# A change to a kernel

A Trainium2 kernel in raw Bass. Each change is traced through the code before it is run; then its result is given, and at the end why.

## The inputs

From the reference program:

~~~python
D_MODEL = 1024
BATCH = 1
SEQ = 256
DEPTH = 2
N_MEM = 256
CONV_WIDTH = D_MODEL
CONV_KERNEL = 31
DIFF_HEADS = 8
DIFF_HEAD_DIM = D_MODEL // DIFF_HEADS // 2
ATTN_WIDTH = DIFF_HEADS * 2 * DIFF_HEAD_DIM
IN_COLS = 2 * CONV_WIDTH + 3 * ATTN_WIDTH + 2 * D_MODEL
Q_BLOCK = 128
ROPE_THETA = 10000.0
X_HEADS = 4
X_HEAD_DIM = D_MODEL // X_HEADS
N_GROUPS = 4
EXPERTS_PER_GROUP = 8
N_EXPERTS = N_GROUPS * EXPERTS_PER_GROUP
TOP_K = 2
EXPERT_FF = D_MODEL // 2
MOE_BLOCK = 128
RMS_EPS = 1e-6
LN_EPS = 1e-5
kernel_name = 'hybrid_conformer_diffattn_hmoe_encoder'
_drawn_inputs = setup_inputs
def setup_inputs(seed: int = 0) -> dict:
    key = jax.random.key(seed)
    ks = iter(jax.random.split(key, 40))
    def w(shape, fan_in):
        return jax.random.normal(next(ks), shape, jnp.float32) * (fan_in ** -0.5)
    def gain(shape):
        return 1.0 + 0.02 * jax.random.normal(next(ks), shape, jnp.float32)
    def small(shape, s):
        return s * jax.random.normal(next(ks), shape, jnp.float32)
    L, D = DEPTH, D_MODEL
    return {
        'x': jax.random.normal(next(ks), (BATCH, SEQ, D), jnp.float32),
        'mem': jax.random.normal(next(ks), (BATCH, N_MEM, D), jnp.float32),
        'positions': jnp.broadcast_to(jnp.arange(SEQ, dtype=jnp.int32), (BATCH, SEQ)),
        'norm_mix_g': gain((L, D)),
        'w_in': w((L, D, IN_COLS), D),
        'conv_dw': w((L, CONV_KERNEL, CONV_WIDTH), CONV_KERNEL),
        'conv_db': small((L, CONV_WIDTH), 0.02),
        'conv_ln_g': gain((L, CONV_WIDTH)),
        'conv_ln_b': small((L, CONV_WIDTH), 0.02),
        'w_conv_out': w((L, CONV_WIDTH, D), CONV_WIDTH),
        'lam_q1': small((L, DIFF_HEAD_DIM), 0.1),
        'lam_k1': small((L, DIFF_HEAD_DIM), 0.1),
        'lam_q2': small((L, DIFF_HEAD_DIM), 0.1),
        'lam_k2': small((L, DIFF_HEAD_DIM), 0.1),
        'subln_g': gain((L, 2 * DIFF_HEAD_DIM)),
        'w_attn_out': w((L, ATTN_WIDTH, D), ATTN_WIDTH),
        'w_out': w((L, D, D), D),
        'norm_mem_g': gain((L, D)),
        'norm_x_g': gain((L, D)),
        'w_xq': w((L, D, D), D),
        'w_xkv': w((L, D, 2 * D), D),
        'w_xo': w((L, D, D), D),
        'norm_ffn_g': gain((L, D)),
        'w_group': w((L, D, N_GROUPS), D),
        'b_group': small((L, N_GROUPS), 0.01),
        'w_router': w((L, D, N_EXPERTS), D),
        'b_router': small((L, N_EXPERTS), 0.01),
        'w1': w((L, N_EXPERTS, D, EXPERT_FF), D),
        'w3': w((L, N_EXPERTS, D, EXPERT_FF), D),
        'w2': w((L, N_EXPERTS, EXPERT_FF, D), EXPERT_FF),
        'final_norm_g': gain((D,)),
    }
def setup_inputs(seed=0):
    import zlib
    import numpy as np
    out = dict(_drawn_inputs(seed))
    spreads = {}
    factors = {'norm_x_g': 5.616, 'b_group': 3.303, 'final_norm_g': 2.925}
    for name, (base, spread) in spreads.items():
        noise = np.random.default_rng([zlib.crc32(name.encode()), seed]).standard_normal(out[name].shape)
        drawn = base * np.exp(spread * noise) if base else spread * noise
        out[name] = __import__('jax').numpy.asarray(drawn.astype(out[name].dtype))
    for name, factor in factors.items():
        out[name] = (out[name] * factor).astype(out[name].dtype)
    return out
~~~

## The kernel

This version passes the check below. Parts that the changes do not touch are left out, as marked.

~~~python
import math
from contextlib import ExitStack
import numpy as np
import concourse.bass as bass
from concourse import mybir
P = 128
F32 = mybir.dt.float32
F32R = mybir.dt.float32r
I32 = mybir.dt.int32
ALU = mybir.AluOpType
ACT = mybir.ActivationFunctionType
AX = mybir.AxisListType
LAYERS = 2
T = 256
TT = T // P
D = 1024
DC = D // P
# ... lines 18 to 22 left out
GROUPS = 4
PER_GROUP = 8
EXPERTS = GROUPS * PER_GROUP
FF = D // 2
FC = FF // P
SLAB = 512
RING = 6
PAIRS = EXPERTS // 2
CAP = 32
MAX_PASSES = T // CAP
HALVES = D // SLAB
R_LNG, R_LNB, R_MIX, R_MEM, R_X, R_FFN = range(6)
ROWS = 6
NR = GROUPS + EXPERTS
K_WR = DC * ROWS
K_RB = K_WR + DC * NR
K_SUB = K_RB + NR
K_LAM = K_SUB + 1
K_XG = K_LAM + 1
NPK = K_XG + DC
# ... lines 43 to 46 left out
C_IOTA = C_MEAN + P
# ... lines 48 to 66 left out
SLABS = ["xk0", "a0", "g0", "a1", "g1", "q0", "q1", "k0", "k1", "v0", "v1", "gc0", "gc1", "ga0", "ga1",
         "xk1", "ao0", "ao1", "co0", "co1", "wo0", "wo1", "xv0", "xv1", "xq0", "xq1", "xo0", "xo1"]
# ... lines 69 to 76 left out
BANKS = 8
# ... lines 78 to 80 left out
EARLY_JOBS = (["xk.0", "xk.1"] + pairs("nm") + pairs("wf") + ["a.0", "a.1", "g.0", "g.1", "a.2", "a.3", "g.2", "g.3"]
              + pairs("f.0") + ["q.0"] + pairs("f.1") + ["q.1", "q.2", "y.0", "y.1", "q.3", "y.2", "y.3", "k.0", "k.1", "k.2"]
              + pairs("ct") + ["k.3"] + pairs("v."))
JOBS = list(EARLY_JOBS)
for _j in range(ATTN_STEPS // 2):
# ... lines 86 to 92 stand in the diff
        banks = (0, 1, 2, 3, 4, 6, 7) if job in EARLY_JOBS else (0, 1) if job.startswith("gate") else (0, 1, 2, 3)
        b = min(banks, key=lambda x: at[x])
        at[b] = n
        used[b] += 1
# ... lines 97 to 103 stand in the diff
        for j in range(4):
            at[f"{kind}.{j}"] = QUARTERS * SLABS.index(f"{kind}{j // 2}") + (1, 3)[j % 2]
    for kind in ("a", "g", "v", "xv", "wo", "xo"):
        for j in range(4):
            at[f"{kind}.{j}"] = QUARTERS * SLABS.index(f"{kind}{j // 2}") + 3
# ... lines 109 to 112 left out
def bank(job):
    return WHERE[job][0]
def turn(job):
    return WHERE[job][1]
# ... lines 117 to 121 left out
class Chain:
# ... lines 123 to 128 left out
    def after(self, n):
        self.eng.wait_ge(self.sem, n)
    def link(self, ins):
        self.after(self.note(ins))
# ... lines 133 to 171 left out
def encoder(nc, consts, x, mem, positions, norm_mix_g, w_in, conv_dw, conv_db, conv_ln_g, conv_ln_b, w_conv_out,
# ... lines 173 to 175 left out
    with ExitStack() as ctx:
# ... lines 177 to 183 left out
        uT = sb("uT", [P, DC, T])
# ... lines 185 to 192 left out
        small = sb("small", [P, 224])
        npass_i = sb("npass_i", [P, 1], I32)
        ps = ctx.enter_context(nc.psum_tensor("ps", [P, 8, SLAB], F32))
# ... lines 196 to 205 left out
        u_s = o_s = m_s = x_s = xo_s = (xsplit[:, 2], xsplit[:, 3])
# ... lines 207 to 230 left out
        uN = rows(6)
# ... lines 232 to 236 left out
        iota = cst[:, C_IOTA:C_IOTA + CAP]
        par = cur[:, 0:K_WR].rearrange("p (c r) -> p c r", c=DC)
        wr = cur[:, K_WR:K_RB].rearrange("p (c n) -> p c n", c=DC)
# ... lines 240 to 242 left out
        expert_gain = cur[:, K_XG:NPK]
# ... lines 244 to 260 left out
        nmx = small[:, 0:32].rearrange("p (s c) -> p s c", s=ATTN_STEPS)
        sm = small[:, 32:64].rearrange("p (s c) -> p s c", s=ATTN_STEPS)
        ssq = small[:, 66:82]
        ss = small[:, 82:84]
        xnm = small[:, 84:92].rearrange("p (s c) -> p s c", s=XHEADS)
        xsm = small[:, 92:100].rearrange("p (s c) -> p s c", s=XHEADS)
        cnt1 = small[:, 100:101]
        thr7 = small[:, 101:108]
        mss = small[:, 112:114]
# ... lines 270 to 275 stand in the diff
        def rt(*shape):
            n = int(np.prod(shape))
            a = rbuf[:, roff[0]:roff[0] + n]
# ... lines 279 to 284 left out
        logit = rt(TT, NR)
# ... lines 286 to 303 left out
        tok_w = rt(TT, EXPERTS)
        tok_w2 = rt(TT, EXPERTS)
        picked = rt(TT, EXPERTS)
        rank = rt(TT, EXPERTS)
        roff[0] = 0
        rbuf = big[:, 3, :]
        sel = rt(TT, 2, CAP)
        spread = rt(TT, 2, 2, CAP)
        xe = rt(DC, 2 * CAP)
        up_t = rt(FC, 2, CAP)
        rbuf = big[:, 4, :]
        roff[0] = 0
        y_sb = rt(SLAB)
        scat = rt(2, T)
        up_sb = rt(SLAB)
        silu_t = rt(FC, 2, CAP)
# ... lines 320 to 336 left out
        sel_ready, spread_ready, xg_done, gt_done, xe_ready, scat_ready, up_half, up_done, up_out, upt_done, silu_ready, \
            upt_ready, y_done, y_out, added = (sem("moe_" + n) for n in (
                "select_ready", "spread_ready", "gathered", "spread_turned", "tokens_ready", "scatter_ready",
                "up_first_half", "up_done", "up_out", "up_turned", "silu_ready", "hidden_ready", "down_done", "down_out", "added"))
        fin_g, fin_ss, fin_var, fin_sq, fin_ch, fin_out, out_done = (sem("final_" + n) for n in (
            "gain_in", "squares", "variance", "root", "chain", "rows_ready", "stored"))
# ... lines 343 to 347 left out
        unread = [sum(WHERE[j][0] == b for j in UNFREED) for b in range(BANKS)]
        full = [layered(USED[b], f"bank_full_{b}") for b in range(BANKS)]
        free = [layered(USED[b] - unread[b], f"bank_free_{b}") for b in range(BANKS)]
        dch, ach = sem("vector_chain"), sem("scalar_chain")
        cur_ready = layered(2, "layer_params_ready")
        ups_used = layered(2, "layer_up_halves_used")
        w_hi, w_lo, w_used = (layered(NQ, "weights_" + n) for n in ("high", "low", "used"))
        hi_ready, lo_ready = layered(2 * DC + 4, "operand_high_ready"), layered(2 * DC + 4, "operand_low_ready")
# ... lines 356 to 362 stand in the diff
        ln_var, ln_root, ln_y = layered(1, "ln_variance"), layered(1, "ln_root"), layered(TT, "ln_scaled")
        qraw_ready, rope_full, rope_ready = (layered(8, n) for n in ("rope_raw_ready", "rope_turned", "rope_ready"))
# ... lines 365 to 370 left out
        o_var, o_root, o_norm = (layered(1, "subln_" + n) for n in ("variance", "root", "ready"))
        xk_ready, xv_ready, merged_ready, xq_ready = (layered(4, n) for n in (
            "xk_ready", "xv_ready", "merged_ready", "xq_ready"))
        h_ready = layered(8, "h_ready")
# ... lines 375 to 382 left out
        def slab_source(name, L):
            kind, half = name[:-1], int(name[-1])
# ... lines 385 to 411 left out
        def _(sp):
# ... lines 413 to 443 left out
            for L in range(LAYERS):
# ... lines 445 to 462 left out
                passes = sp.value_load(npass_i[0:1, 0:1], min_val=1, max_val=MAX_PASSES)
# ... lines 464 to 469 left out
            for s in range(TT):
                sp.wait_ge(fin_out, s + 1)
                sp.dma_start(out[0, s * P:(s + 1) * P, :], uN[:, s, :]).then_inc(out_done, 16)
            sp.wait_ge(out_done, 16 * TT)
        @block.gpsimd
        def _(pool):
# ... lines 476 to 485 left out
            for i in range(LAYERS):
                src = memT[:].rearrange("p c t -> p (c t)") if i == 0 else big[:, 1 + i, :]
                pool.dma_start(mem_t_dram[(i - 1) % LAYERS], src).then_inc(st_msto, 16)
# ... lines 489 to 521 left out
        def _(act):
# ... lines 523 to 525 left out
            for row, s in ((R_LNG, conv_ln_g), (R_LNB, conv_ln_b), (R_MIX, norm_mix_g), (R_MEM, norm_mem_g),
                           (R_X, norm_x_g), (R_FFN, norm_ffn_g)):
                act.dma_start(prow[row:row + 1], s.rearrange("(o l) d -> o l d", o=1)).then_inc(par_in, 16)
# ... lines 529 to 535 left out
            for s in range(TT):
                act.activation(uT[:, s * FC:(s + 1) * FC, :].rearrange("p c t -> p (c t)"), memN[:, s, :], ACT.Square,
                               accum_out=mss[:, s:s + 1]).then_inc(st_mss, 1)
# ... lines 539 to 543 left out
            act.activation(small[:, 108:112], small[:, 104:108], ACT.Exp).then_inc(st_exp, 1)
            u = act.alloc_register("act_unit")
            act.reg_mov(u, 0)
            def evac(job, dst, func=ACT.Copy, scale=1.0):
                b = bank(job)
                act.wait_ge(*due(full[b], turn(job)))
                src = ps[:, b, :]
                if len(dst.shape) == 3:
                    src = src.rearrange("p (c t) -> p c t", c=2)
                return act.activation(dst, src, func, scale=scale)
            act.wait_ge(x_in, 16)
            for L in range(LAYERS):
# ... lines 556 to 568 left out
                def squares(n):
                    for s in range(TT):
                        if n > 0:
                            act.wait_ge(*due(h_ready, 4 * (n - 1) + 3 + s))
                        act.activation(uN[:, s, :], h[:, s, :], ACT.Square,
                                       accum_out=ss[:, s:s + 1]).then_inc(n_ss, 1)
                    root(n)
                def root(n):
                    act.wait_ge(*due(n_var, n + 1))
                    act.activation(ss, ss, ACT.Sqrt).then_inc(n_root, 1)
                def scale_rows(n, tiles):
                    act.wait_ge(*due(n_inv, n + 1))
# ... lines 581 to 588 stand in the diff
                            ins = act.activation(dst[:, 2 * j + c, :], ps[:, b, c * T:(c + 1) * T], ACT.Copy,
                                                 scale=par[:, 2 * j + c, row:row + 1])
                            if c == 0:
                                ins.then_inc(n_turned, 1)
                            else:
                                ins.then_inc(free[b], 1)
                def turned_high(kind, dst, row):
                    for j in range(4):
                        b = bank(f"{kind}{j}")
                        act.wait_ge(*due(full[b], turn(f"{kind}{j}")))
                        for c in range(2):
                            act.activation(dst[0][:, 2 * j + c, :], ps[:, b, c * T:(c + 1) * T], ACT.Copy,
                                           scale=par[:, 2 * j + c, row:row + 1]).then_inc(hi_ready, 1)
                def out(job, dst, ready, n, func=ACT.Copy, scale=1.0):
# ... lines 603 to 606 left out
                    act.sem_inc(free[bank(job)], 1)
# ... lines 608 to 615 left out
                else:
                    act.wait_ge(added, act.snap(u))
                    act.activation(uN[:, 1, :], h_sum(1), ACT.Square, accum_out=ss[:, 1:2]).then_inc(n_ss, 1)
                    act.wait_ge(row_taken, L)
                    act.activation(uN[:, 0, :], h[:, 0, :], ACT.Square, accum_out=ss[:, 0:1]).then_inc(n_ss, 1)
# ... lines 621 to 628 left out
                act.wait_ge(*due(cur_ready, 1))
                turned_high("nm", u_s, R_MIX)
                for j in range(4):
                    ahead(f"wf{j}")
                    b = bank(f"wf{j}")
                    act.wait_ge(*due(full[b], turn(f"wf{j}")))
# ... lines 635 to 637 left out
                    act.sem_inc(free[b], 1)
# ... lines 639 to 642 left out
                def y_out(half):
                    for b in range(TT):
                        out(f"y.{2 * half + b}", y_conv[:, b, half * SLAB:(half + 1) * SLAB], conv_y, 2 * half + b + 1)
                def silu_columns():
                    for j in range(4):
                        b = bank(f"ct{j}")
                        act.wait_ge(*due(full[b], turn(f"ct{j}")))
                        for c in range(2):
# ... lines 651 to 655 left out
                            else:
                                ins.then_inc(free[b], 1)
# ... lines 658 to 702 left out
                for j in range(4):
                    act.wait_ge(*due(full[bank(f"oT{j}")], turn(f"oT{j}")))
# ... lines 705 to 712 left out
                for j in range(4):
                    act.wait_ge(*due(free[bank(f"ct{j}")], turn(f"ct{j}")))
# ... lines 715 to 723 left out
                def xexp(hd):
                    act.wait_ge(*due(xnm_ready, hd + 1))
                    for s in range(TT):
                        act.activation(E[:, hd % 2, s, :], ps[:, 4 + hd % 2, s * T:(s + 1) * T], ACT.Exp,
                                       bias=xnm[:, hd, s:s + 1], accum_out=xsm[:, hd, s:s + 1]).then_inc(xexp_ready, 1)
# ... lines 729 to 742 left out
                xexp(2)
                xturn(1)
                xexp(3)
# ... lines 746 to 753 stand in the diff
                                   h[:, s, :].rearrange("t (k p c) -> t k p c", k=2, c=DC // 2), ACT.Copy,
                                   scale=ss[:, s:s + 1]).then_inc(n_ready_act, 1)
                act.wait_ge(*due(r_diff, 1))
# ... lines 757 to 760 left out
                passes = act.value_load(npass_i[0:1, 0:1], min_val=1, max_val=MAX_PASSES)
                def pair():
                    n = act.snap(u)
# ... lines 764 to 768 left out
                    act.activation(up_sb.rearrange("t (c p) -> t p c", c=FC), ps[:, 1, :].rearrange("t (p c) -> t p c", c=FC),
                                   ACT.Copy).then_inc(up_out, 1)
                    act.wait_ge(upt_done, n + 1)
                    a4 = ps[:, 2, :].rearrange("p (f e w s) -> p f e w s", f=FC, e=2, w=2)
                    act.activation(silu_t, a4[:, :, :, 0, :], ACT.Silu).then_inc(silu_ready, 1)
                    act.reg_add(u, u, 1)
# ... lines 775 to 787 left out
            act.wait_ge(added, act.snap(u))
            for s in range(TT):
                act.activation(uT[:, s * FC:(s + 1) * FC, :].rearrange("p c t -> p (c t)"), h_sum(s), ACT.Square,
                               accum_out=ss[:, s:s + 1]).then_inc(fin_ss, 1)
            act.wait_ge(fin_var, 1)
            act.activation(ss, ss, ACT.Sqrt).then_inc(fin_sq, 1)
        @block.vector
        def _(dve):
# ... lines 796 to 815 left out
            dve.tensor_scalar(mss, mss, 1.0 / D, RMS_EPS, ALU.mult, ALU.add).then_inc(st_mvar, 1)
# ... lines 817 to 828 left out
            dve.tensor_reduce(small[:, 104:108], lp, AX.X, ALU.add).then_inc(st_dot, 1)
# ... lines 830 to 840 left out
            for j in range(4):
                for i in range(LAYERS):
                    gain = pk[:, i, 0:K_WR].rearrange("p (c r) -> p c r", c=DC)[:, 2 * j:2 * j + 2, R_MEM]
                    dst = memT if i == 0 else chunks(1 + i)
                    ins = dve.tensor_tensor(dst[:, 2 * j:2 * j + 2, :],
                                            ps[:, j, :].rearrange("p (c t) -> p c t", c=2),
                                            gain.unsqueeze(2).to_broadcast([P, 2, T]), ALU.mult)
# ... lines 848 to 851 left out
            for L in range(LAYERS):
# ... lines 853 to 860 left out
                def low_ahead(job):
                    low_to(LAST_QUARTER[job] + SPLITS)
                def both(job):
                    return ps[:, bank(job), :].rearrange("p (c t) -> p c t", c=2)
# ... lines 865 to 871 stand in the diff
                    dve.reciprocal(ss, ss).then_inc(n_inv, 1)
                    dve.wait_ge(*due(n_inv, n + 1))
                def norm(n):
# ... lines 875 to 882 stand in the diff
                                          ALU.mult).then_inc(free[bank(job)], 1)
                def low(job, dst, c, n, have, scale, ready):
# ... lines 885 to 889 left out
                def turned_low(kind, dst, row, n):
                    for c in range(DC):
                        low(f"{kind}{c // 2}", dst, c, 1, (hi_ready, n + 2 * (c // 2) + 2), par[:, c, row:row + 1], lo_ready)
                        if c % 2:
                            dve.wait_ge(*due(lo_ready, n + c + 1))
                            dve.sem_inc(free[bank(f"{kind}{c // 2}")], 1)
# ... lines 896 to 900 left out
                if L > 0:
                    dve.wait_ge(added, dve.snap(u))
                    dve.tensor_copy(h[:, 0, :], h_sum(0)).then_inc(row_taken, 1)
                    dve.wait_ge(row_taken, L)
                dve.tensor_copy(cur[:, 0:K_WR], pk[:, L, 0:K_WR]).then_inc(cur_ready, 1)
                dve.wait_ge(*due(cur_ready, 1))
# ... lines 907 to 911 left out
                def gated(j):
                    job, s, half = f"a.{j}", j % 2, j // 2
                    low_ahead(f"g.{j}")
                    dve.wait_ge(*due(sig_ready, j + 1))
                    dve.wait_ge(*due(full[bank(job)], turn(job)))
# ... lines 917 to 919 left out
                    dve.sem_inc(free[bank(job)], 1)
                def products(half):
                    for b in range(TT):
                        for r in range(2):
                            job = f"f.{half}{2 * b + r}"
                            dve.wait_ge(*due(full[bank(job)], turn(job)))
# ... lines 926 to 928 left out
                            dve.tensor_tensor(prods[r][0:PROD, b, cols], ps[0:PROD, bank(job), :], taps_f[0:PROD, r, cols],
                                              ALU.mult).then_inc(free[bank(job)], 1)
                def row_stats():
# ... lines 932 to 939 left out
                    dve.tensor_scalar(ln_rs, ln_mv[:, :, 1], LN_EPS, None, ALU.add).then_inc(ln_var, 1)
# ... lines 941 to 954 left out
                dve.tensor_copy(cur[:, K_WR:NPK], pk[:, L, K_WR:NPK]).then_inc(cur_ready, 1)
                dve.wait_ge(*due(cur_ready, 2))
# ... lines 957 to 959 left out
                for j in range(8):
# ... lines 961 to 970 left out
                    dve.tensor_tensor(dst, rt1, rt2, ALU.add).then_inc(rope_ready, 1)
# ... lines 972 to 985 left out
                for s in range(ATTN_STEPS):
# ... lines 987 to 998 left out
                    dve.scalar_tensor_tensor(amix[:, s % 2, :], E[:, s % 2, 0, :], rc[:, 0:1], etmp, ALU.mult,
                                             ALU.add).then_inc(a_ready, 1)
                    if s % 2 == 1:
                        job = f"gate.{s // 2}"
                        g, j = ((gate_c, s // 2) if s < 8 else (gate_a, s // 2 - 4))
                        dve.wait_ge(*due(full[bank(job)], turn(job)))
                        dve.tensor_copy(g[:, 2 * j:2 * j + 2, :], both(job)).then_inc(gate_raw, 1)
                        dve.wait_ge(*due(gate_raw, s // 2 + 1))
                        dve.sem_inc(free[bank(job)], 1)
# ... lines 1008 to 1011 left out
                dve.tensor_scalar(ssq, ssq, 1.0 / P, LN_EPS, ALU.mult, ALU.add).then_inc(o_var, 1)
# ... lines 1013 to 1018 left out
                for j in range(4):
                    low(f"oT{j}", o_s, 2 * j, 2, (hi_ready, DC + j + 1), sub_col, lo_ready)
                    dve.wait_ge(*due(lo_ready, DC + j + 1))
                    dve.sem_inc(free[bank(f"oT{j}")], 1)
# ... lines 1023 to 1028 left out
                for j in range(4):
                    job = f"ao.{j}"
                    low_ahead(job)
                    dve.wait_ge(*due(full[bank(job)], turn(job)))
                    mg[j] = ch.note(dve.tensor_tensor(merged[:, 2 * j:2 * j + 2, :], both(job),
                                                      gate_a[:, 2 * j:2 * j + 2, :], ALU.mult))
                    ch.after(mg[j])
                    dve.sem_inc(free[bank(job)], 1)
                for j in range(4):
                    job = f"co.{j}"
                    low_ahead(job)
                    dve.wait_ge(*due(full[bank(job)], turn(job)))
                    g = gate_c[:, 2 * j:2 * j + 2, :]
                    ch.link(dve.tensor_tensor(g, both(job), g, ALU.mult))
                    dve.sem_inc(free[bank(job)], 1)
                    m = merged[:, 2 * j:2 * j + 2, :]
                    hi, lo = (d[:, 2 * j:2 * j + 2, :] for d in m_s)
                    dve.tensor_tensor(hi, m, g, ALU.add).then_inc(m_hi, 1)
# ... lines 1047 to 1054 stand in the diff
                        hs = h[:, s, half * SLAB:(half + 1) * SLAB]
                        dve.tensor_tensor(hs, hs, ps[:, bank(job), :], ALU.add).then_inc(h_ready, 1)
                        dve.wait_ge(*due(h_ready, base + j + 1))
                        dve.sem_inc(free[bank(job)], 1)
                dve.wait_ge(*due(merged_ready, 4))
                dve.sem_inc(ahead_free, 1)
                add_to_h("wo.", 0)
                norm(1)
                low_ahead("xv.0")
                turned_low("nx", x_s, R_X, DC + 4)
                low_ahead("xv.2")
                for j in range(3):
                    low_ahead(f"xq.{j}")
                def xmax(hd):
                    dve.wait_ge(*due(xs_full, hd + 1))
                    dve.tensor_reduce(xnm[:, hd, :], ps[:, 4 + hd % 2, :].rearrange("p (s k) -> p s k", s=TT), AX.X,
# ... lines 1071 to 1077 left out
                def px_out(hd):
                    job = f"px{hd}"
                    dve.wait_ge(*due(full[bank(job)], turn(job)))
                    hi, lo = (d[:, 2 * hd:2 * hd + 2, :] for d in xo_s)
# ... lines 1082 to 1085 left out
                    dve.sem_inc(free[bank(job)], 1)
                xmax(0)
                xscale(0)
                low_ahead("xq.3")
                low_to(QUARTERS * (len(SLABS) - 1))
                for hd in range(1, XHEADS):
                    xmax(hd)
                    xscale(hd)
                    if hd >= 2:
# ... lines 1095 to 1111 stand in the diff
                dve.tensor_tensor(d_g, lg, over(m_g, GROUPS), ALU.subtract).then_inc(r_diff, 1)
                ch.link(dve.tensor_tensor(eq_g, lg, over(m_g, GROUPS), ALU.is_equal))
                ch.link(dve.tensor_tensor(eq_g, eq_g, desc(GROUPS), ALU.mult))
                ch.link(dve.tensor_reduce(mx_g, eq_g, AX.X, ALU.max))
                ch.link(dve.tensor_tensor(oh_g, eq_g, over(mx_g, GROUPS), ALU.is_equal))
                ch.link(dve.tensor_scalar(oh_g, oh_g, -1.0, 1e30, ALU.add, ALU.mult))
                for s in range(TT):
                    ch.link(dve.tensor_tensor(masked[:, s, :].rearrange("p (g e) -> p g e", g=GROUPS),
                                              logit[:, s, GROUPS:NR].rearrange("p (g e) -> p g e", g=GROUPS),
                                              oh_g[:, s, :].unsqueeze(2).to_broadcast([P, GROUPS, PER_GROUP]), ALU.add))
                for top, oh in ((top1, oh1), (top2, oh2)):
                    ch.link(dve.tensor_reduce(top, masked, AX.X, ALU.max))
                    ch.link(dve.tensor_tensor(first, masked, over(top, EXPERTS), ALU.is_equal))
                    ch.link(dve.tensor_tensor(first, first, desc(EXPERTS), ALU.mult))
                    ch.link(dve.tensor_reduce(mx_e, first, AX.X, ALU.max))
                    ch.link(dve.tensor_tensor(oh, first, over(mx_e, EXPERTS), ALU.is_equal))
                    if oh is oh1:
                        ch.link(dve.scalar_tensor_tensor(masked, oh1, -3e30, masked, ALU.mult, ALU.add))
                dve.tensor_tensor(gap, top2, top1, ALU.subtract).then_inc(r_gap, 1)
                dve.tensor_tensor(picked, oh1, oh2, ALU.add).then_inc(r_mask, 1)
                dve.wait_ge(*due(r_exp, 1))
                ch.link(dve.tensor_reduce(g_w, e_g, AX.X, ALU.add))
                ch.link(dve.reciprocal(g_w, g_w))
                dve.wait_ge(*due(r_gexp, 1))
                ch.link(dve.tensor_scalar(w_1, e_gap, 1.0, None, ALU.add))
# ... lines 1137 to 1139 left out
                ch.link(dve.tensor_tensor(tok_w, oh1, over(w_1, EXPERTS), ALU.mult))
                ch.link(dve.tensor_tensor(tok_w2, oh2, over(w_2, EXPERTS), ALU.mult))
                ch.link(dve.tensor_tensor(tok_w, tok_w, tok_w2, ALU.add))
                rkb = ps[:, bank("rank"), :]
                dve.wait_ge(*due(full[bank("rank")], turn("rank")))
                ch.link(dve.tensor_scalar(rank, rkb[:, 0:TT * EXPERTS].rearrange("p (s e) -> p s e", s=TT), float(D), 1.0,
# ... lines 1146 to 1152 stand in the diff
                ch.link(dve.tensor_reduce(cnt1, thr7, AX.X, ALU.add))
# ... lines 1154 to 1184 stand in the diff
            dve.wait_ge(fin_sq, 1)
            fc.link(dve.reciprocal(ss, ss))
            dve.wait_ge(fin_g, 16)
            dve.wait_ge(added, dve.snap(u))
            for s in range(TT):
                dve.scalar_tensor_tensor(uN[:, s, :], h_sum(s), ss[:, s:s + 1],
                                         memT[:, 0:FC, :].rearrange("p c t -> p (c t)"), ALU.mult,
                                         ALU.mult).then_inc(fin_out, 1)
        @block.tensor
        def _(pe):
# ... lines 1195 to 1204 left out
            def turn_rows(dst, src, j):
# ... lines 1206 to 1217 left out
            for L in range(LAYERS):
                due = layer_counts(L)
                def begin(job):
                    if turn(job) > 1:
                        pe.wait_ge(*due(free[bank(job)], turn(job) - 1))
                    return ps[:, bank(job), :]
                owed = []
                def settle():
                    for job in owed:
                        pe.wait_ge(*due(full[bank(job)], turn(job)))
                        pe.sem_inc(w_used, 1)
                    owed.clear()
                def used(last, job, more=()):
                    if job is None:
                        last.then_inc(w_used, 1)
                    else:
                        last.then_inc(full[bank(job)], 1)
# ... lines 1235 to 1248 left out
                def col_jobs(kind, slab, jobs, xs, after=None, have=None):
                    q = QUARTERS * SLABS.index(slab)
                    for n, j in enumerate(jobs):
# ... lines 1252 to 1256 left out
                        if after:
                            after(j)
                def row_jobs(kind, slab, jobs, xs, after=None, have=None):
                    q0 = QUARTERS * SLABS.index(slab)
                    dst = [begin(f"{kind}{j}") for j in jobs]
                    for c in range(QUARTERS):
                        q = q0 + c
                        hi, lo = split_quarter(q, 0), split_quarter(q, 1)
                        pe.wait_ge(*due(w_hi, q + 1))
                        if have is not None:
                            pe.wait_ge(*due(have[0], have[1] + (c + 1) * have[2]))
                        for s in range(TT):
                            for k in range(2):
                                xh, xl = (d[:, 2 * c + k, s * P:(s + 1) * P] for d in xs)
                                pe.matmul(dst[s], xh, hi[:, k, :], start=(c == 0 and k == 0), stop=False)
                                pe.matmul(dst[s], xl, hi[:, k, :], start=False, stop=False)
                        settle()
                        pe.wait_ge(*due(w_lo, q + 1))
                        for s in range(TT):
                            for k in range(2):
                                last = pe.matmul(dst[s], xs[0][:, 2 * c + k, s * P:(s + 1) * P], lo[:, k, :],
                                                 start=False, stop=(c == QUARTERS - 1 and k == 1))
# ... lines 1279 to 1288 stand in the diff
                settle()
                pe.wait_ge(*due(n_ready, 1))
                pe.wait_ge(*due(n_ready_act, 1))
                turn_norm("nm", uN)
                def taps_transform():
                    pe.wait_ge(taps_landed, L * 48 + 48)
                    for r in range(2):
                        for half in range(HALVES):
                            job = f"wf{2 * r + half}"
                            dst = begin(job)
                            pe.matmul(dst[0:PROD, :], taps_m[:, r * PROD:(r + 1) * PROD],
                                      taps_in[:, half * SLAB:(half + 1) * SLAB], start=True,
                                      stop=True).then_inc(full[bank(job)], 1)
                def forward(half):
                    for b in range(TT):
                        for r in range(2):
                            job = f"f.{half}{2 * b + r}"
                            dst = begin(job)
                            pe.wait_ge(*due(glu_ready, 2 * half + 2))
                            for s in range(TT):
                                last = pe.matmul(dst[0:PROD, :], fwd[b][s][:, r * PROD:(r + 1) * PROD],
                                                 glu[:, s, half * SLAB:(half + 1) * SLAB], start=(s == 0), stop=(s == TT - 1))
                            last.then_inc(full[bank(job)], 1)
                def backward(half):
                    for b in range(TT):
                        job = f"y.{2 * half + b}"
                        dst = begin(job)
                        for r in range(2):
                            pe.wait_ge(*due(free[bank(f"f.{half}{2 * b + r}")], turn(f"f.{half}{2 * b + r}")))
                            last = pe.matmul(dst, inv[r], prods[r][0:PROD + 1 - r, b, half * SLAB:(half + 1) * SLAB],
                                             start=(r == 0), stop=(r == 1))
                        last.then_inc(full[bank(job)], 1)
                def turn_conv():
                    pe.wait_ge(*due(ln_y, TT))
                    for j in range(4):
                        turn_rows(begin(f"ct{j}"), y_conv, j).then_inc(full[bank(f"ct{j}")], 1)
# ... lines 1325 to 1327 left out
                row_jobs("a.", "a1", (2, 3), u_s)
                row_jobs("g.", "g1", (2, 3), u_s)
                forward(0)
                def rotate(j):
                    pe.wait_ge(*due(qraw_ready, j + 1))
                    if j >= 1:
                        pe.wait_ge(*due(rope_ready, j))
                    pe.matmul(ps[:, ROPE_BANK, :], rot, qraw[:, j % 2].rearrange("p c t -> p (c t)"), start=True,
                              stop=True).then_inc(rope_full, 1)
                def after_q(j):
                    if j == 0:
                        forward(1)
                    else:
                        rotate(j - 1)
                    if j >= 2:
                        backward(j - 2)
                def after_k(j):
                    rotate(j + 3)
                    if j == 2:
                        turn_conv()
                col_jobs("q.", "q0", (0, 1), u_s, after_q)
# ... lines 1349 to 1355 stand in the diff
                    hd, t = s // TT, s % TT
                    if s >= 2:
# ... lines 1358 to 1403 left out
                for j in range(4):
# ... lines 1405 to 1409 left out
                    last.then_inc(full[bank(f"oT{j}")], 1)
# ... lines 1411 to 1445 left out
                def xvalues(hd):
# ... lines 1447 to 1454 left out
                    last.then_inc(full[bank(f"px{hd}")], 1)
                col_jobs("xq.", "xq0", (0, 1), x_s, have=(lo_ready, DC + 4, 1))
                def xq_job(j):
                    dst = begin(f"xq.{j}")
# ... lines 1459 to 1467 left out
                for hd in range(2, XHEADS + 2):
                    if hd < XHEADS:
                        xscores(hd)
                    if hd - 1 < XHEADS:
# ... lines 1472 to 1493 stand in the diff
                                  start=True, stop=True)
                pe.wait_ge(*due(r_mask, 1))
                dst = ps[:, bank("rank"), :]
# ... lines 1497 to 1500 left out
                pe.matmul(dst[:, 2 * EXPERTS:3 * EXPERTS], mean_m, picked[:, 1, :], start=False,
                          stop=True).then_inc(full[bank("rank")], 1)
                def pair(first=False):
                    n = pe.snap(u)
                    pe.wait_ge(sel_ready, n + 1)
                    for c in range(DC):
                        for s in range(TT):
                            last = pe.matmul(ps[:, 0, c * 2 * CAP:(c + 1) * 2 * CAP], uN[:, s, c * P:(c + 1) * P],
                                             sel[:, s].rearrange("p e s -> p (e s)"), start=(s == 0), stop=(s == TT - 1))
                    last.then_inc(xg_done, 1)
                    pe.wait_ge(spread_ready, n * 2 + 2)
                    for s in range(TT):
                        last = pe.transpose(ps[:, 2, s * P:(s + 1) * P],
                                            spread[:, s].rearrange("p e w s -> p (e w s)"), ident)
                    last.then_inc(gt_done, 1)
                    pe.wait_ge(xe_ready, n + 1)
# ... lines 1517 to 1544 left out
                    pe.wait_ge(upt_ready, n + 1)
                    for e in range(2):
                        pe.wait_ge(down_in[e], n * 16 + 16)
                    for f in range(FC):
                        for j in range(4):
                            e, half = j // 2, j % 2
# ... lines 1551 to 1554 left out
                    last.then_inc(y_done, 1)
                    pe.wait_ge(y_done, n + 1)
                    pe.sem_inc(freed[1], 2)
                    pe.wait_ge(y_out, n + 1)
# ... lines 1559 to 1569 left out
                passes = pe.value_load(npass_i[0:1, 0:1], min_val=1, max_val=MAX_PASSES)
# ... lines 1571 to 1592 left out
~~~

## The check

Each version is built for the chip and then run in the instruction-level simulator with its race detector on. The run must end, and the outputs must be finite and agree with the reference within bounds. A version can fail by a data race, a semaphore race, a deadlock, NaN or inf, wrong values, a read of memory that it has not written, or a refusal by the build. The simulator fills memory that was never written with NaN and refuses most reads of bytes that still belong to an earlier tile.

## Change 1, to the kernel above

~~~diff
--- before.py
+++ after.py
@@ -86,7 +86,7 @@
     JOBS += [f"gate.{_j}"]
 JOBS += ["xk.2"] + pairs("oT") + ["xk.3"] + pairs("ao.") + pairs("co.") + pairs("wo.")
 JOBS += ["xv.0", "xv.1"] + pairs("nx") + ["xv.2", "xv.3"] + pairs("xq.") + pairs("px") + pairs("xo.") + pairs("nf")
-JOBS += ["router", "rank"]
+JOBS += ["router0", "router1", "rank"]
 def banks_of_jobs():
     where, used, at = {}, [0] * BANKS, [-1] * BANKS
     for n, job in enumerate(JOBS):
@@ -97,7 +97,7 @@
         where[job] = (b, used[b])
     return where, used
 WHERE, USED = banks_of_jobs()
-UNFREED = ("router", "rank")
+UNFREED = ("router0", "router1", "rank")
 def last_quarters():
     at = {}
     for kind in ("q", "k", "xk", "ao", "co", "xq"):
@@ -270,6 +270,7 @@
         ln_stats = small[:, 120:144].rearrange("p (s h w) -> p s h w", s=TT, h=HALVES)
         ln_mv = small[:, 144:148].rearrange("p (s w) -> p s w", s=TT)
         ln_rs = small[:, 148:150]
+        half_ss = small[:, 152:156].rearrange("p (s h) -> p s h", s=TT)
         ahead_buf = [[big[:, b, :].rearrange("p (c n) -> p c n", c=DC // 2) for b in half] for half in ((0, 5), (1, 2))]
         rbuf = work
         roff = [0]
@@ -356,7 +357,7 @@
         mem_hi, mem_lo, m_hi, xo_hi = (layered(4, n) for n in ("memory_high", "memory_low", "merged_high", "cross_high"))
         conv_hi_ready, conv_lo_ready = (layered(1, n) for n in ("conv_high_ready", "conv_low_ready"))
         n_ss, n_var, n_root, n_inv, n_ready, n_turned, n_ready_act = (layered(c, "norm_" + n) for c, n in (
-            (3 * TT, "squares"), (3, "variance"), (3, "root"), (3, "root_inverse"), (2, "first_rows_ready"),
+            (4 * TT, "squares"), (3, "variance"), (3, "root"), (3, "root_inverse"), (2, "first_rows_ready"),
             (2, "columns_ready"), (2 + TT, "other_rows_ready")))
         sig_ready, glu_ready, taps_ready, conv_y, ln_out = (layered(4, n) for n in (
             "glu_sigmoid_ready", "glu_ready", "conv_taps_transformed", "conv_rows_ready", "ln_silu_ready"))
@@ -581,8 +582,12 @@
                     for s in tiles:
                         act.activation(uN[:, s, :], h[:, s, :], ACT.Copy,
                                        scale=ss[:, s:s + 1]).then_inc(n_ready_act, 1)
-                def turned(kind, dst, row):
-                    for j in (1, 3):
+                def half_squares(half):
+                    for s in range(TT):
+                        act.wait_ge(*due(h_ready, 4 + 2 * half + s + 1))
+                        act.activation(uN[:, s, half * SLAB:(half + 1) * SLAB], h[:, s, half * SLAB:(half + 1) * SLAB], ACT.Square,
+                                       accum_out=half_ss[:, s, half:half + 1]).then_inc(n_ss, 1)
+                def turned(kind, dst, row, j):
                         b = bank(f"{kind}{j}")
                         act.wait_ge(*due(full[b], turn(f"{kind}{j}")))
                         for c in range(2):
@@ -746,8 +751,11 @@
                 xturn(2)
                 xturn(3)
                 split_to(NQ)
-                squares(2)
-                turned("nf", uT, R_FFN)
+                half_squares(0)
+                turned("nf", uT, R_FFN, 1)
+                half_squares(1)
+                turned("nf", uT, R_FFN, 3)
+                root(2)
                 act.wait_ge(*due(n_inv, 3))
                 for s in range(TT):
                     act.activation(uN[:, s, :].rearrange("t (k c p) -> t k p c", k=2, c=DC // 2),
@@ -865,7 +873,9 @@
                 def bcast(job, n, row):
                     return par[:, n:n + 2, row].unsqueeze(2).to_broadcast([P, 2, T])
                 def variance(n):
-                    dve.wait_ge(*due(n_ss, TT * (n + 1)))
+                    dve.wait_ge(*due(n_ss, TT * (n + 1) if n < 2 else 4 * TT))
+                    if n == 2:
+                        ch.link(dve.tensor_reduce(ss, half_ss, AX.X, ALU.add))
                     dve.tensor_scalar(ss, ss, 1.0 / D, RMS_EPS, ALU.mult, ALU.add).then_inc(n_var, 1)
                 def inverse(n):
                     dve.wait_ge(*due(n_root, n + 1))
@@ -875,8 +885,7 @@
                     variance(n)
                     inverse(n)
                     dve.tensor_scalar(uN[:, 0, :], h[:, 0, :], ss[:, 0:1], None, ALU.mult).then_inc(n_ready, 1)
-                def turned(kind, dst, row):
-                    for j in (0, 2):
+                def turned(kind, dst, row, j):
                         job = f"{kind}{j}"
                         dve.wait_ge(*due(full[bank(job)], turn(job)))
                         dve.tensor_tensor(dst[:, 2 * j:2 * j + 2, :], both(job), bcast(job, 2 * j, row),
@@ -1047,8 +1056,8 @@
                     ch.link(dve.tensor_tensor(m, m, g, ALU.add))
                     dve.wait_ge(*due(m_hi, j + 1))
                     dve.tensor_tensor(lo, m, hi.bitcast(F32), ALU.subtract).then_inc(merged_ready, 1)
-                def add_to_h(kind, base):
-                    for j in range(4):
+                def add_to_h(kind, base, jobs=range(4)):
+                    for j in jobs:
                         job, s, half = f"{kind}{j}", j % 2, j // 2
                         low_ahead(job)
                         dve.wait_ge(*due(full[bank(job)], turn(job)))
@@ -1095,17 +1104,21 @@
                         px_out(hd - 2)
                 px_out(2)
                 px_out(3)
-                add_to_h("xo.", 4)
+                add_to_h("xo.", 4, (0, 1))
+                low_ahead("xo.2")
+                turned("nf", uT, R_FFN, 0)
+                add_to_h("xo.", 4, (2, 3))
+                turned("nf", uT, R_FFN, 2)
                 variance(2)
-                turned("nf", uT, R_FFN)
                 inverse(2)
                 def over(a, n):
                     return a.unsqueeze(2).to_broadcast([P, TT, n])
                 def desc(n):
                     return cst[:, C_DESC + EXPERTS - n:C_DESC + EXPERTS].unsqueeze(1).to_broadcast([P, TT, n])
-                dve.wait_ge(*due(full[bank("router")], turn("router")))
                 for s in range(TT):
-                    ch.link(dve.scalar_tensor_tensor(logit[:, s, :], ps[:, bank("router"), s * NR:(s + 1) * NR],
+                    dve.wait_ge(*due(full[bank(f"router{s}")], turn(f"router{s}")))
+                for s in range(TT):
+                    ch.link(dve.scalar_tensor_tensor(logit[:, s, :], ps[:, bank(f"router{s}"), 0:NR],
                                                      ss[:, s:s + 1], rb, ALU.mult, ALU.add))
                 lg = logit[:, :, 0:GROUPS]
                 ch.link(dve.tensor_reduce(m_g, lg, AX.X, ALU.max))
@@ -1146,7 +1159,30 @@
                                           ALU.mult, ALU.add))
                 ch.link(dve.tensor_tensor(rank, rank, picked, ALU.mult))
                 ch.link(dve.tensor_scalar(rank, rank, -1.0, None, ALU.add))
+                def two(tokens, i):
+                    return tokens[:, :, 2 * i:2 * i + 2] if isinstance(i, int) else tokens[:, :, bass.ds(i * 2, 2)]
+                def pair_head(n, i):
+                    dve.tensor_tensor(sel, two(rank, i).unsqueeze(3).to_broadcast([P, TT, 2, CAP]),
+                                      iota.unsqueeze(1).unsqueeze(1).to_broadcast([P, TT, 2, CAP]),
+                                      ALU.is_equal).then_inc(sel_ready, 1)
+                    dve.wait_ge(sel_ready, n + 1)
+                    for dup in range(2):
+                        dve.tensor_tensor(spread[:, :, :, dup, :], sel,
+                                          two(tok_w, i).unsqueeze(3).to_broadcast([P, TT, 2, CAP]),
+                                          ALU.mult).then_inc(spread_ready, 1)
+                def pair_tail(n):
+                    dve.wait_ge(xg_done, n + 1)
+                    dve.tensor_tensor(xe, ps[:, 0, :].rearrange("p (c s) -> p c s", c=DC),
+                                      expert_gain.unsqueeze(2).to_broadcast([P, DC, 2 * CAP]),
+                                      ALU.mult).then_inc(xe_ready, 1)
+                    dve.wait_ge(silu_ready, n + 1)
+                    a4 = ps[:, 2, :].rearrange("p (f e w s) -> p f e w s", f=FC, e=2, w=2)
+                    dve.tensor_tensor(up_t, silu_t, a4[:, :, :, 1, :], ALU.mult).then_inc(upt_ready, 1)
+                    dve.wait_ge(y_done, n + 1)
+                    dve.tensor_copy(y_sb, ps[:, 3, :]).then_inc(y_out, 1)
+                    dve.reg_add(u, u, 1)
                 ch.link(dve.tensor_reduce(cnt1, rkb[:, TT * EXPERTS:(TT + 1) * EXPERTS], AX.X, ALU.max))
+                pair_head(dve.snap(u), 0)
                 ch.link(dve.tensor_scalar(cnt1, cnt1, float(D), None, ALU.mult))
                 ch.link(dve.tensor_tensor(thr7, cst[:, C_THR:C_THR + MAX_PASSES - 1],
                                           cnt1.to_broadcast([P, MAX_PASSES - 1]), ALU.is_lt))
@@ -1154,31 +1190,23 @@
                 dve.tensor_scalar(npass_i[:], cnt1, 1.0, None, ALU.add).then_inc(rank_ready, 1)
                 dve.wait_ge(*due(rank_ready, 1))
                 dve.sem_inc(np_ready, 1)
+                pair_tail(dve.snap(u))
+                with dve.Fori(1, PAIRS) as i:
+                    n = dve.snap(u)
+                    pair_head(n, i)
+                    pair_tail(n)
                 passes = dve.value_load(npass_i[0:1, 0:1], min_val=1, max_val=MAX_PASSES)
-                with dve.Fori(0, passes) as _p:
-                    with dve.Fori(0, PAIRS) as i:
-                        n = dve.snap(u)
-                        dve.tensor_tensor(sel, rank[:, :, bass.ds(i * 2, 2)].unsqueeze(3).to_broadcast([P, TT, 2, CAP]),
-                                          iota.unsqueeze(1).unsqueeze(1).to_broadcast([P, TT, 2, CAP]),
-                                          ALU.is_equal).then_inc(sel_ready, 1)
-                        dve.wait_ge(sel_ready, n + 1)
-                        for dup in range(2):
-                            dve.tensor_tensor(spread[:, :, :, dup, :], sel,
-                                              tok_w[:, :, bass.ds(i * 2, 2)].unsqueeze(3).to_broadcast([P, TT, 2, CAP]),
-                                              ALU.mult).then_inc(spread_ready, 1)
-                        dve.wait_ge(xg_done, n + 1)
-                        dve.tensor_tensor(xe, ps[:, 0, :].rearrange("p (c s) -> p c s", c=DC),
-                                          expert_gain.unsqueeze(2).to_broadcast([P, DC, 2 * CAP]),
-                                          ALU.mult).then_inc(xe_ready, 1)
-                        dve.wait_ge(silu_ready, n + 1)
-                        a4 = ps[:, 2, :].rearrange("p (f e w s) -> p f e w s", f=FC, e=2, w=2)
-                        dve.tensor_tensor(up_t, silu_t, a4[:, :, :, 1, :], ALU.mult).then_inc(upt_ready, 1)
-                        dve.wait_ge(y_done, n + 1)
-                        dve.tensor_copy(y_sb, ps[:, 3, :]).then_inc(y_out, 1)
-                        dve.reg_add(u, u, 1)
-                    dve.drain()
-                    dve.tensor_scalar(rank, rank, -float(CAP), None, ALU.add)
-                    dve.drain()
+                with dve.If(passes > 1):
+                    with dve.Fori(1, passes) as _p:
+                        dve.drain()
+                        dve.tensor_scalar(rank, rank, -float(CAP), None, ALU.add)
+                        dve.drain()
+                        with dve.Fori(0, PAIRS) as i:
+                            n = dve.snap(u)
+                            pair_head(n, i)
+                            pair_tail(n)
+                    dve.nop()
+                dve.nop()
             fc = Chain(dve, fin_ch)
             dve.wait_ge(fin_ss, TT)
             dve.tensor_scalar(ss, ss, 1.0 / D, RMS_EPS, ALU.mult, ALU.add).then_inc(fin_var, 1)
@@ -1279,10 +1307,10 @@
                             if c == QUARTERS - 1 and s < TT - 1:
                                 last.then_inc(full[bank(f"{kind}{jobs[s]}")], 1)
                         used(last, f"{kind}{jobs[-1]}" if c == QUARTERS - 1 else None)
-                        if after and c == 0:
-                            after()
-                def turn_norm(kind, src):
-                    for j in range(4):
+                        if after:
+                            after(c)
+                def turn_norm(kind, src, jobs=range(4)):
+                    for j in jobs:
                         job = f"{kind}{j}"
                         turn_rows(begin(job), src, j).then_inc(full[bank(job)], 1)
                 col_jobs("xk.", "xk0", (0, 1), mem_s, have=(mem_lo, 0, 2))
@@ -1349,7 +1377,7 @@
                 col_jobs("q.", "q1", (2, 3), u_s, after_q)
                 col_jobs("k.", "k0", (0, 1), u_s, after_k)
                 col_jobs("k.", "k1", (2, 3), u_s, after_k)
-                row_jobs("v.", "v0", (0, 1), u_s, lambda: rotate(7))
+                row_jobs("v.", "v0", (0, 1), u_s, lambda c: rotate(7) if c == 0 else None)
                 row_jobs("v.", "v1", (2, 3), u_s)
                 settle()
                 def scores(s):
@@ -1472,22 +1500,31 @@
                         xturn(hd - 1)
                     xvalues(hd - 2)
                 row_jobs("xo.", "xo0", (0, 1), xo_s, have=(xo_ready, 0, 1))
-                row_jobs("xo.", "xo1", (2, 3), xo_s)
+                def route(ks):
+                    for s in range(TT):
+                        dst = begin(f"router{s}")
+                        for k in ks:
+                            if s == 0 and k % 2 == 0:
+                                pe.wait_ge(*due(free[bank(f"nf{k // 2}")], turn(f"nf{k // 2}")))
+                                if k % 4 == 2:
+                                    pe.wait_ge(*due(n_turned, k // 4 + 1))
+                            last = pe.matmul(dst[:, 0:NR], uT[:, k, s * P:(s + 1) * P], wr[:, k, :],
+                                             start=(k == 0), stop=(k == DC - 1))
+                        if ks[-1] == DC - 1:
+                            last.then_inc(full[bank(f"router{s}")], 1)
+                def route_first_half(c):
+                    if c == 0:
+                        pe.wait_ge(*due(h_ready, 6))
+                        turn_norm("nf", h, (0, 1))
+                    if c == 2:
+                        pe.wait_ge(*due(cur_ready, 2))
+                        route(range(DC // 2))
+                row_jobs("xo.", "xo1", (2, 3), xo_s, route_first_half)
                 settle()
                 pe.sem_inc(freed[1], LATE_STEPS)
                 pe.wait_ge(*due(h_ready, 8))
-                turn_norm("nf", h)
-                pe.wait_ge(*due(cur_ready, 2))
-                dst = begin("router")
-                for s in range(TT):
-                    for k in range(DC):
-                        if s == 0 and k % 2 == 0:
-                            pe.wait_ge(*due(free[bank(f"nf{k // 2}")], turn(f"nf{k // 2}")))
-                            if k % 4 == 2:
-                                pe.wait_ge(*due(n_turned, k // 4 + 1))
-                        last = pe.matmul(dst[:, s * NR:(s + 1) * NR], uT[:, k, s * P:(s + 1) * P], wr[:, k, :],
-                                         start=(k == 0), stop=(k == DC - 1))
-                last.then_inc(full[bank("router")], 1)
+                turn_norm("nf", h, (2, 3))
+                route(range(DC // 2, DC))
                 for s in range(TT):
                     for half in range(HALVES):
                         pe.matmul(ps[:, 4 + 2 * s + half, :], ident, h[:, s, half * SLAB:(half + 1) * SLAB],
~~~

### Trace

1. Hunks in order.
 - JOBS: `router` becomes `router0`, `router1`, and both are in UNFREED.
 - `half_ss` = small[:, 152:156].
 - `n_ss` is now layered(4*TT).
 - ACT gains `half_squares(half)`, and `turned(...)` now takes one j. The tail becomes half 0, nf1, half 1, nf3, `root(2)`.
 - DVE `variance(2)` waits for 4*TT and reduces half_ss to ss. `turned` takes one j and `add_to_h` takes jobs.
 - DVE's tail is reordered, and the logits are read from two banks.
 - DVE pair code is split into `pair_head` and `pair_tail`. Pair 0's head moves before the pass count, and later passes move under `If(passes > 1)`.
 - PE `row_jobs` calls `after(c)` every quarter, `turn_norm` takes jobs, and the v call uses a lambda.
 - PE does nf0, nf1 and half of the router inside the xo1 slab.

2. Banks. Late non-gate jobs choose the least recently used of 0..3, so they cycle with period four. Call the cycle O0..O3, starting at xk.2. The jobs before xo.0 number 1+4+1+4+4+4+2+4+2+4+4 = 34, so xo.0=O2, xo.1=O3, xo.2=O0, xo.3=O1. Then nf0=O2, nf1=O3, nf2=O0, nf3=O1, router0=O2, router1=O3, rank=O0. While xo.2 and xo.3 accumulate in O0 and O1, the inserted PE work writes only O2 and O3. No `start` there clears the bits of an open group, because a zero region is one bank.

3. Split router group. First half: `begin("router0")` waits for free of turn-1, which is nf0's release, and k=0 has start=True. `begin("router1")` waits for nf1's release. The second half calls `begin` again; the same wait is already met and k=4..7 has start=False. Between the halves PE writes nf2 (O0), nf3 (O1) and xo.2/xo.3, never O2 or O3, so the bits stay set. `stop` and the full increment come at k=7, once per s. DVE waits for both.

4. Inputs of route. k=0 waits for free nf0 (DVE, chunks 0,1). k=2 waits for free nf1 (ACT's c=1) and n_turned 1 (c=0). k=4 waits for nf2, k=6 for nf3 and n_turned 2. Each `turned` on ACT adds one to n_turned, j=1 before j=3. The s=1 matmuls follow the same waits in PE order. The counts agree.

5. h and the transposes. `h_ready` 6 means xo.0 and xo.1 are added: base 4, j=0,1, s=0,1, half 0. nf0 and nf1 cover columns 0..511, which is that half. DVE's later adds write columns 512..1023, so the ranges do not meet. nf2 and nf3 come after `h_ready` 8.

6. Can the new PE waits deadlock? After xo1's c=0, PE waits for h_ready 6. DVE needs full xo.1 (already issued by PE) and low splits up to LAST_QUARTER 107+SPLITS. DVE then runs `low_ahead("xo.2")` before `turned(... 0)`. The last low split is quarter 111, and a slot reuse would need use of quarter 111-SPLITS, at most 110. Quarter 110 is c=2, whose `used(last, None)` increment precedes `after(2)`. So PE's wait for nf0 at c=2 does not hold back what DVE needs. The body of low_to is left out, but this holds for any SPLITS of at least 1.
 - xo1's c=0 itself needs w_lo 109. DVE reaches 107+SPLITS before adding xo.0, and is free afterwards to run `low_ahead("xo.2")`. The add of xo.1 depends only on a full already issued, so c=0 is supplied.
 - The owed w_used of xo.1 is settled between hi and lo of c=0, before any of this.

7. ACT order. `split_to(NQ)` completes first and may need use of a late quarter, again at most 110, which PE reaches without nf. Then half_squares(0) waits for h_ready 5, 6, and nf1 needs PE's transposes after c=0. half_squares(1) waits for 7, 8: DVE adds xo.2/xo.3 after nf0, and PE fills them at c=3 once route's first half has nf0 and nf1. nf3 follows PE after h_ready 8. `root(2)` waits for n_var 3, and DVE's `variance(2)` waits for n_ss 8. No cycle forms.

8. n_ss counts: norm 0 gives 2, norm 1 gives 2, norm 2 gives 4, so 8 = 4*TT per layer. Norm 1's threshold is 4, as before. All increments are ACT's.

9. half_ss. Four accum_out cells are written before the reduce reads them. `tensor_reduce` over X of [P,2,2] gives [P,2], and `ch.link` closes the same-engine read by tensor_scalar, which matters since the Trainium skill's VectorE page says DRAIN does not make that safe. Do columns 152:156 collide? Printed views end at 150; lines 244 to 260 are left out, so this is unsettled, though small is 224 wide.

10. Earlier writes to uN and uT. uN junk squares now start at h_ready 5, and nf0 writes uT while xo.2 runs. PE's xo matmuls read xsplit and the split weights, not uN or uT. Earlier PE readers finished before xo.0's full, since matmuls complete in order. ACT's final uN rows follow n_inv 3, which follows every n_ss.

11. Moved pair_head(0). It reads rank (linked), tok_w (linked) and iota, and writes sel and spread in big[:, 3]; cnt1 and thr7 lie in small. Once sel_ready fires, PE may overwrite banks 0..3. Are logits and rank still being read there? The logit reads are linked, and the last `rkb` read is `ch.link(dve.tensor_reduce(cnt1, rkb...))`, immediately before pair_head. That closes it. uN is covered too: DVE has waited for r_exp, which ACT issues after its uN rows. Old users of big[:, 3] on PE precede the rank full wait.

12. The rank matmul prints no begin. Its bank O0 was nf2's, released before route's k=4. Banks 4..7 for the residual follow h_ready 8 as before.

13. Pass loops. u advances 1 + 15 + 16*(passes-1) = 16*passes, the number of pairs of the old loop. For passes=1 the If is skipped, and for 2 it subtracts CAP once between drains, then runs 16 pairs. Old rank during pass p was rank-32p; the new value is the same. Pair 1's sel write follows y_done of pair 0, hence PE's reads. The dropped final decrement has no reader.

14. Other callers of the changed helpers: the v call takes c and rotates only at c==0. Callers in lines left out cannot be checked. Each tensor_tensor has at most one PSUM input, and the logits take one.

15. Weighing: no fault is found on printed lines. The riskiest new access is PE's write of banks 0..3 for pair 0, earlier than before, closed by the linked cnt1 reduce; next is the split router accumulation, closed by the bank rotation of step 2. Residual risk lies in the unseen use of small 152:156 and unseen tenants of uT. The forecast is a pass.

Verdict before the run: it passes the check (chance of passing: 82 in 100).

### Result

The version passed the check. It also gave the right result on a Trainium2 chip.

## Why change 1 passed

A near version failed with a data race:

~~~text
PsumBankConflict: PSUM bank conflict (core 0): PE WRITE(ps) and the earlier DVE READ(ps) both use PSUM bank 2, partitions 0-31, and nothing orders them: the earlier instruction is DVE instruction #414 and engine PE is only synchronized with DVE instructions through #413.
Prior Instruction I-3289 : DVE TensorReduce out=[dt.float32@small_set+100:[[224, 128], [1, 1]]] in=[dt.float32@ps_set+1088:[[4096, 128], [1, 32]]] op=AluOpType.max axis=AxisListType.X  update:S[vector_chain]++1
[cut]
~~~

From that version to this one:

~~~diff
--- before.py
+++ after.py
@@ -1182,6 +1182,6 @@
                     dve.tensor_copy(y_sb, ps[:, 3, :]).then_inc(y_out, 1)
                     dve.reg_add(u, u, 1)
+                ch.link(dve.tensor_reduce(cnt1, rkb[:, TT * EXPERTS:(TT + 1) * EXPERTS], AX.X, ALU.max))
                 pair_head(dve.snap(u), 0)
-                ch.link(dve.tensor_reduce(cnt1, rkb[:, TT * EXPERTS:(TT + 1) * EXPERTS], AX.X, ALU.max))
                 ch.link(dve.tensor_scalar(cnt1, cnt1, float(D), None, ALU.mult))
                 ch.link(dve.tensor_tensor(thr7, cst[:, C_THR:C_THR + MAX_PASSES - 1],
~~~

The riskiest point is starting pair 0 early. `pair_head(dve.snap(u), 0)` raises `sel_ready` and `spread_ready`, which PE awaits before writing `ps[:, 0, ...]` and then transposing into `ps[:, 2, ...]`. The "rank" job's result lies in bank 2: the message's input offset 1088 is 2 x 512 + 64, and 64 is `TT * EXPERTS`. The linked cnt1 reduce is the last reader of `rkb`, and it stands before `pair_head`. `ch.link` makes DVE wait for its completion before anything of the head is issued, so either semaphore implies the read is over.

The near version issues the head first. Its message names that reduce as DVE #414, with PE synchronized only through #413, and the conflict is on bank 2. The PE writer is not named; likely it is the transpose of `spread`, released by the second `spread_ready` increment.

The deciding rule is in the PSUM page: two engines on one bank and 32-partition quadrant at once collide, whatever the columns. The message reports the same kind of conflict. The semaphore order comes from the code. The near version on a chip: not run.

The trace in hindsight. Step 11 decided it. It named the cnt1 reduce as the last `rkb` read, linked just before `pair_head`. One statement in it is false: "Once sel_ready fires, PE may overwrite banks 0..3". `sel_ready` alone opens bank 0. Bank 2 also needs `spread_ready` at `n * 2 + 2`. The closure is unaffected.

The counts hold: 34 jobs before xo.0, 8 `n_ss` per layer, quarters 108 to 111 for xo1, 16 pairs per pass. Step 2's O0 for rank fits the message's bank 2.

Steps 9, 10, 12 and 14 rested partly on left-out lines. The pass settles, in the simulator, the doubts about small columns 152:156 and uT; the chip run shows only a right result.

To carry over. When the first signal of a later phase is moved ahead of other work on the same engine, find the last read of every PSUM bank that the signal lets PE overwrite, and check that this read stands ahead of the signalling compute instruction on the same engine, or is waited for before the signalling instruction is issued.
